# A change to a kernel

A Trainium2 kernel in Tile. Each change is traced through the code before it is run; then its result is given, and at the end why.

## The inputs

From the reference program:

~~~python
D_MODEL = 1024
BATCH = 1
SEQ = 512
DEPTH = 2
HEAD_DIM = 64
N_GROUP_HEADS = 4
GROUP_WIDTH = N_GROUP_HEADS * HEAD_DIM
MIX_WIDTH = 4 * GROUP_WIDTH
MLA_Q_RANK = 256
MLA_KV_RANK = 128
MLA_NOPE = 64
MLA_ROPE = 32
MLA_V = 64
SWA_KV_HEADS = 2
SWA_WINDOW = 128
IDX_HEADS = 8
IDX_DIM = 32
DSA_TOPK = 256
FOX_HEADS = 4
D_FF = 4 * D_MODEL
ROPE_THETA = 10000.0
Q_BLOCK = 128
EPS = 1e-6
IN_SPLITS = (
    MLA_Q_RANK, MLA_KV_RANK, MLA_ROPE,
    GROUP_WIDTH, SWA_KV_HEADS * HEAD_DIM, SWA_KV_HEADS * HEAD_DIM,
    GROUP_WIDTH, GROUP_WIDTH, GROUP_WIDTH, IDX_HEADS * IDX_DIM, IDX_DIM, IDX_HEADS,
    GROUP_WIDTH, GROUP_WIDTH, GROUP_WIDTH, FOX_HEADS,
)
IN_WIDTH = sum(IN_SPLITS)
DEPTH_2 = 1
HEADS_PER_GROUP = 8
ATTN_GROUPS = ((128, 1), (512, 4), (2048, 16))
N_GROUPS = len(ATTN_GROUPS)
N_ATTN_HEADS = N_GROUPS * HEADS_PER_GROUP
ATTN_WIDTH = HEADS_PER_GROUP * HEAD_DIM
QKV_WIDTH = N_GROUPS * 3 * ATTN_WIDTH
BLOCK = 128
POOL_WINDOWS = (2, 4, 8, 16)
def setup_inputs(seed=0):
    out = dict(first_inputs(seed))
    for name, value in second_inputs(seed + 1).items():
        if name != "x":
            out[name + "_2"] = value
    return out
def setup_inputs(seed=0):
    import zlib
    import numpy as np
    out = dict(_drawn_inputs(seed))
    spreads = {}
    factors = {'mla_q_norm': 8.0,
     'mla_kv_norm': 6.039,
     'swa_sinks': 8.0,
     'fox_b_f': 2.867,
     'norm_g_2': 3.683,
     'b_ada_2': 8.0,
     'pool_scale_2': 3.308}
    for name, (base, spread) in spreads.items():
        noise = np.random.default_rng([zlib.crc32(name.encode()), seed]).standard_normal(out[name].shape)
        drawn = base * np.exp(spread * noise) if base else spread * noise
        out[name] = __import__('jax').numpy.asarray(drawn.astype(out[name].dtype))
    for name, factor in factors.items():
        out[name] = (out[name] * factor).astype(out[name].dtype)
    return out
~~~

## The kernel

This version passes the check below. Parts that the changes do not touch are left out, as marked.

~~~python
import math
from contextlib import ExitStack
import numpy as np
import concourse.bass as bass
import concourse.tile as tile
from concourse import mybir
from concourse._compat import with_exitstack
from concourse.masks import make_identity
F32 = mybir.dt.float32
F32R = mybir.dt.float32r
AF = mybir.ActivationFunctionType
ALU = mybir.AluOpType
PSUM = bass.MemoryType.PSUM
DRAM = bass.MemoryType.DRAM
P = 128
S = 512
NB = S // P
D = 1024
KD = D // P
DFF = 4096
HALF = 512
NEG = -1.0e30
TAKEN = -3.0e38
# ... lines 24 to 32 stand in the diff
FULL = ((0,), (1, 3), (2,))
BAND = ((0, 2), (1, 3))
A_Q, A_KV, A_KR = 0, 256, 384
B_Q, B_K, B_V = 416, 672, 800
C_Q, C_K, C_V = 928, 1184, 1440
C_I, C_W = 1696, 1984
D_Q, D_K, D_V, D_F = 1992, 2248, 2504, 2760
IN_W = 2764
I_N = D_Q - C_I
QKV2, Z2, U2, ZP2, GA2, GP2 = 0, 4608, 5120, 5632, 6144, 7168
def f(ap):
    return ap.bitcast(F32)
def halves(ap):
    return ap[:, :HALF], ap[:, HALF:]
class Kern:
    def __init__(self, ctx, tc, t):
# ... lines 49 to 54 left out
        self.hp = E(tc.tile_pool(name="hp", bufs=1))
        self.wp = E(tc.tile_pool(name="wp", bufs=1))
        self.tmp = E(tc.tile_pool(name="tmp", bufs=1))
        self.small = E(tc.tile_pool(name="small", bufs=1))
        self.dram = E(tc.tile_pool(name="dram", bufs=1, space=DRAM))
        self.ps = E(tc.tile_pool(name="ps", bufs=2, space=PSUM))
# ... lines 61 to 64 left out
        self.x = self.xp.tile([P, NB, D], F32, tag="x", name="x")
# ... lines 66 to 69 left out
        self.lo_engine = nc.gpsimd
# ... lines 71 to 78 left out
    def name(self, s):
        self.n += 1
        return f"{s}_{self.n}"
    def psum(self, tag, cols=HALF):
        return self.ps.tile([P, cols], F32, tag=tag, name=self.name(tag), bufs=BANKS[tag])
    def scratch(self):
        return self.tmp.tile([P, D], F32, tag="tmp", name=self.name("tmp"), bufs=TMPS)
    def half(self):
        return self.tmp.tile([P, S], F32, tag="t2", name=self.name("t2"), bufs=HALVES)
    def stat(self, cols=16):
        return self.small.tile([P, 16], F32, tag="st", name=self.name("st"), bufs=11)[:, :cols]
# ... lines 90 to 113 left out
        hi = self.wp.tile([P, 1024], F32R, tag="whi", name=self.name("whi"), bufs=HIS)[:, :m]
# ... lines 115 to 126 left out
    def mm3(self, out, lhsT, rhs, first, last):
        mm = self.nc.tensor.matmul
        mm(out, lhsT[0], rhs[0], start=first, stop=False)
        mm(out, lhsT[0], rhs[1], start=False, stop=False)
        mm(out, lhsT[1], rhs[0], start=False, stop=last)
    def split(self, hi, lo, src, scale=None):
        if scale is None:
            self.nc.scalar.activation(hi, src, AF.Copy)
            self.nc.vector.tensor_tensor(lo, src, f(hi), ALU.subtract)
        else:
            self.nc.scalar.activation(hi, src, AF.Copy, scale=scale)
            self.nc.vector.scalar_tensor_tensor(lo, src, scale, f(hi), ALU.mult, ALU.subtract)
    def token_proj(self, hT, chunks, blk, cols):
        out = self.psum("acc")[:, :cols]
        kts = [(c, k) for c in chunks for k in range(c[0].shape[1])]
        for n, (c, k) in enumerate(kts):
            tok = slice(blk * P, (blk + 1) * P)
            self.mm3(
                out,
                (hT[0][:, n, tok], hT[1][:, n, tok]),
# ... lines 147 to 151 left out
    def feature_proj(self, hT, chunk, at, tag="acc"):
        out = self.psum(tag)
        kt = chunk[0].shape[1]
        for k in range(kt):
            self.mm3(
                out,
                (chunk[0][:, k, at : at + P], chunk[1][:, k, at : at + P]),
# ... lines 159 to 163 left out
    def rstd(self, ss, width):
        v = self.stat(ss.shape[1])
        self.nc.vector.tensor_scalar(v, ss, 1.0 / width, EPS, ALU.mult, ALU.add)
        return self.rsqrt(v)
    def rsqrt(self, v):
        nc = self.nc
        n = v.shape[1]
        y, a = self.stat(n), self.stat(n)
        nc.scalar.activation(a, v, AF.Ln)
        nc.scalar.activation(y, a, AF.Exp, scale=-0.5)
        nc.vector.tensor_tensor(a, y, y, ALU.mult)
        nc.vector.tensor_tensor(a, a, v, ALU.mult)
# ... lines 176 to 181 stand in the diff
        return r
    def new_hT(self):
        return (
            self.hp.tile([P, KD, S], F32R, tag="hTh", name=self.name("hTh")),
            self.hp.tile([P, KD, S], F32R, tag="hTl", name=self.name("hTl")),
        )
    def norm_to_hT(self, g):
# ... lines 189 to 198 stand in the diff
        self.turns += 1
        return self.psum(("tp", "tq", "tp")[self.turns % 3])
    def turn(self, hT, h, b):
        for q in range(2):
            pt = self.turn_bank()
            for k in range(4):
                at = (q * 4 + k) * P
                self.nc.tensor.transpose(pt[:, k * P : (k + 1) * P], h[:, at : at + P], self.ident)
            o = [t[:, q * 4 : q * 4 + 4, b * P : (b + 1) * P] for t in hT]
            self.split(o[0], o[1], pt.rearrange("p (k c) -> p k c", k=4))
    def rope(self, dst, src, tab, b):
        nc = self.nc
        H, d = src.shape[1], src.shape[2]
# ... lines 212 to 216 left out
        nc.vector.tensor_tensor(dst, src, full, ALU.mult)
        nc.vector.tensor_tensor(t[:, :, 0:h], src[:, :, h:d], lo_s, ALU.mult)
        nc.vector.tensor_tensor(t[:, :, h:d], src[:, :, 0:h], hi_s, ALU.mult)
        nc.gpsimd.tensor_tensor(dst, dst, t, ALU.add)
    def seg(self):
        return tuple(
            self.att.tile([P, 4, S], F32R, tag="seg", name=self.name("seg"), bufs=SEGS) for _ in range(2)
        )
    def new_v(self):
        return tuple(
            self.att.tile([P, NB, P], F32R, tag="v", name=self.name("v"), bufs=self.vbufs) for _ in range(2)
        )
# ... lines 229 to 236 stand in the diff
        offs, tot = [], 0
        for k0, n, _ in spans:
            offs.append(tot)
            tot += n
        pb = self.att.tile([P, 1280], F32, tag="p", name=self.name("p"), bufs=PBUFS)
        hd["p"], hd["at"] = pb, offs
        mx, sm, nm, rc = (self.astat() for _ in range(4))
        for i, (k0, n, mask) in enumerate(spans):
            sc = self.psum("sc")[:, :n]
            tok = slice(i * P, (i + 1) * P)
            self.mm3(
                sc, tuple(a[:, tok] for a in hd["q"]), tuple(a[:, k0 : k0 + n] for a in hd["k"]), True, True
# ... lines 249 to 251 left out
            nc.vector.tensor_tensor_reduce(
                out=pb[:, offs[i] : offs[i] + n], in0=sc, in1=mask, scale=1.0, scalar=TAKEN,
                op0=ALU.add, op1=ALU.max, accum_out=mx[:, i : i + 1],
            )
        if hd.get("sink") is not None:
            nc.vector.tensor_scalar(nm, mx, hd["sink"], -1.0, ALU.max, ALU.mult)
        else:
            nc.vector.tensor_scalar(nm, mx, -hd["scale"], None, ALU.mult)
        for i, (k0, n, _) in enumerate(spans):
            s = pb[:, offs[i] : offs[i] + n]
            nc.scalar.activation(
                s, s, AF.Exp, bias=nm[:, i : i + 1], scale=hd["scale"], accum_out=sm[:, i : i + 1]
            )
        if hd.get("sink") is not None:
            es = self.astat()
            nc.scalar.activation(es, nm, AF.Exp, bias=hd["sink"])
            nc.vector.tensor_tensor(sm, sm, es, ALU.add)
        nc.vector.reciprocal(rc, sm)
        for i, (k0, n, _) in enumerate(spans):
            s = pb[:, offs[i] : offs[i] + n]
            nc.scalar.activation(s, s, AF.Copy, scale=rc[:, i : i + 1])
    def new_pt(self):
        return self.att.tile([P, 2, S], F32R, tag="pt", name=self.name("pt"), bufs=self.pts)
    def mixed_pair(self, heads, v, order):
# ... lines 276 to 278 left out
        for x, hd in enumerate(heads):
            self.softmax(hd)
            spans = hd["spans"]
            pv = self.psum("pv")
            nmm = 0
            for group in order:
                pt = self.psum("tp")
                at, cols = 0, []
                for j in group:
                    who = [i for i, (k0, n, _) in enumerate(spans) if k0 <= j * P < k0 + n]
                    cols.append((j, at, who))
                    for i in who:
                        src = hd["at"][i] + j * P - spans[i][0]
                        nc.tensor.transpose(pt[:, at : at + P], hd["p"][:, src : src + P], self.ident)
                        at += P
                th = self.new_pt()
                self.split(th[:, 0, :at], th[:, 1, :at], pt[:, :at])
# ... lines 296 to 316 stand in the diff
                        n == len(mixes) - 1,
                    )
                xs = self.x[:, b, half * HALF : (half + 1) * HALF]
                self.nc.vector.tensor_tensor(xs, out, xs, ALU.add)
    def plan_layer(self, l):
        t, ch = self.t, self.chunk
        w_in = t["w_in"][l]
        plan = []
        def tok(a, z, kt):
            for k in range(0, KD, kt):
                plan.append(ch(w_in[k * P : min(k + kt, KD) * P, a:z]))
        def out(br):
            for half in range(2):
                plan.append(
                    ch(t["w_out"][l, br * 256 : (br + 1) * 256, half * HALF : (half + 1) * HALF])
                )
        for what in ORDER:
            if what == "L":
                tok(A_Q, B_Q, 2)
            elif what == "I":
                tok(C_I, D_Q, 3)
            elif what == "A":
                plan.append(ch(t["mla_w_uq"][l]))
                plan.append(ch(t["mla_w_ukv"][l]))
            elif what in "Z123":
                pass
            elif what == "B":
                for a in (B_Q, B_K):
                    tok(a, a + 256, 4)
            elif what == "C":
                for a in (C_Q, C_K, C_V):
                    tok(a, a + 256, 4)
            elif what == "D":
                for n in range(4):
                    plan.append(ch(w_in[:, D_Q + n * P : D_Q + (n + 1) * P]))
            elif what == "V":
                tok(D_V, IN_W, 3)
            else:
                out("abcd".index(what))
        for c in range(8):
            for n in range(4):
                a = c * HALF + n * P
                plan.append(ch(t["w_up"][l, :, a : a + P]))
                if l == 0 and 4 * c + n in range(4, 28):
                    part, k = divmod(4 * c + n - 4, KD)
# ... lines 362 to 386 left out
    def indexer(self, l, hT):
# ... lines 388 to 390 left out
        acc = self.att.tile([P, 256 + 384 + 512], F32, tag="dsa", name=self.name("dsa"), bufs=1)
# ... lines 392 to 397 left out
        def rotate(b):
            pj = self.token_proj(hT, chunks, b, I_N)
# ... lines 400 to 418 left out
    def index_scores(self, b):
# ... lines 420 to 426 left out
        qst = self.att.tile([P, 8, P], F32R, tag="pt", name=self.name("qst"), bufs=self.pts)
# ... lines 428 to 434 left out
        for h in range(8):
            sc = self.psum("sc")[:, :n]
            nc.tensor.matmul(sc, qst[:, h], kst[:, :n], start=True, stop=True)
            e = self.att.tile([P, S], F32, tag="bias", name=self.name("rel"), bufs=2)[:, :n]
# ... lines 439 to 442 left out
    def lagged(self, first, then):
        last = first(0)
        for b in range(1, NB + 1):
            now = first(b) if b < NB else None
            then(b - 1, last)
            last = now
    def topk(self, b):
        nc = self.nc
        at = self.tc.cur_priority
        self.tc.cur_priority = at + 20000
        a, n = self.dsa[b]
        for _ in range(TOPK // 8):
# ... lines 455 to 459 left out
    def roped(self, hT, ch, sg, at, take=None):
        nc = self.nc
        step = 2 if take else 1
        def rotate(b):
            pj = self.token_proj(hT, ch, b, 256)
# ... lines 465 to 467 left out
            self.rope(rv[:, ::step], pj[:, :n].rearrange("p (h c) -> p h c", c=64), self.rope64, b)
            if take:
                nc.gpsimd.tensor_copy(rv[:, 1::2], rv[:, ::2])
                take(b, pj[:, n:256])
            return r
        def turn(b, r):
            pt = self.psum("tq")[:, :256]
            for c in range(2):
                nc.tensor.transpose(pt[:, c * P : (c + 1) * P], r[:, c * P : (c + 1) * P], self.ident)
            o = [t[:, at : at + 2, b * P : (b + 1) * P] for t in sg]
            self.split(o[0], o[1], pt.rearrange("p (m c) -> p m c", m=2))
        self.lagged(rotate, turn)
    def layer(self, l, hT):
        mixed = {}
        for what in ORDER:
            if what == "L":
                self.latent_inputs(l, hT)
            elif what == "I":
                self.indexer(l, hT)
            elif what in "123":
                self.index_scores(int(what))
                self.topk(int(what))
            elif what == "A":
                self.lat += (self.weights(2),)
                mixed["a"] = [self.latent_pair(0)]
            elif what == "Z":
                mixed["a"].append(self.latent_pair(1))
            elif what == "B":
                mixed["b"] = self.window(l, hT)
            elif what == "C":
                mixed["c"] = self.selected(l, hT)
            elif what == "D":
                mixed["d"] = self.forgetting(l, hT)
# ... lines 501 to 507 stand in the diff
        g = self.half()[:, :384]
        nc.sync.dma_start(g[:, 0:256], t["mla_q_norm"][l].partition_broadcast(P))
        nc.sync.dma_start(g[:, 256:384], t["mla_kv_norm"][l].partition_broadcast(P))
        cT = [self.mix() for _ in range(3)]
        kr = self.att.tile([P, NB, 32], F32, tag="kr", name=self.name("kr"), bufs=1)
        ss = self.stat(2 * NB).rearrange("p (b k) -> p b k", b=NB)
        hs = [self.scratch() for _ in range(2)]
        part = (slice(0, 256), slice(256, 384))
        at = lambda b: hs[b // 2][:, b % 2 * 512 : b % 2 * 512 + 384]
        for b in range(NB):
            pj = self.token_proj(hT, ch, b, 416)
            c = at(b)
            nc.scalar.activation(c, pj[:, 0:384], AF.Copy)
            self.rope(kr[:, b].unsqueeze(1), pj[:, 384:416].unsqueeze(1), self.rope32, b)
            e = self.half()
            for k, cs in enumerate(part):
                nc.scalar.activation(e[:, cs], c[:, cs], AF.Square, accum_out=ss[:, b, k : k + 1])
        nc.vector.tensor_scalar(ss[:, :, 1], ss[:, :, 1], 2.0, None, ALU.mult)
        r = self.rstd(ss.rearrange("p b k -> p (b k)"), 256)
        for b in range(NB):
            c = at(b)
            for k, cs in enumerate(part):
                nc.vector.scalar_tensor_tensor(
                    c[:, cs], c[:, cs], r[:, 2 * b + k : 2 * b + k + 1], g[:, cs], ALU.mult, ALU.mult
# ... lines 532 to 535 left out
            tok = slice(b * P, (b + 1) * P)
            for k in range(3):
                self.split(cT[k][:, 0, tok], cT[k][:, 1, tok], pt[:, k * P : (k + 1) * P])
        self.lat = (cT, kr)
    def latent_pair(self, n):
# ... lines 541 to 544 left out
        def heads(b):
            tok = slice(b * P, (b + 1) * P)
# ... lines 547 to 552 left out
            qk = self.half()[:, :384].rearrange("p (h c) -> p h c", c=96)
            src = pq[:, :192].rearrange("p (h c) -> p h c", c=96)
# ... lines 555 to 561 left out
            src = pk[:, :256].rearrange("p (h c) -> p h c", c=128)
# ... lines 563 to 566 left out
        def turn(b, qk):
            pt = self.psum("tq")
            for c in range(4):
                nc.tensor.transpose(pt[0:96, c * P : (c + 1) * P], qk[:, c], self.ident)
            o = [x[0:96, :, b * P : (b + 1) * P] for x in sg]
            self.split(o[0], o[1], pt[0:96].rearrange("p (m c) -> p m c", m=4))
        self.lagged(heads, turn)
        return self.mixed_pair([dict(
            q=tuple(x[0:96, a] for x in sg), k=tuple(x[0:96, 2 + a] for x in sg), spans=self.full_spans,
            scale=96.0 ** -0.5,
        ) for a in range(2)], v, FULL)
    def two_pairs(self, sg, vs, order, **kw):
        out = []
        for n in range(2):
            heads = []
            for a in range(2):
                rows = slice(a * 64, a * 64 + 64)
# ... lines 584 to 588 left out
    def window(self, l, hT):
# ... lines 590 to 593 left out
        vs = [self.new_v() for _ in range(2)]
# ... lines 595 to 601 left out
        return self.two_pairs(
            sg, vs, BAND, spans=spans, scale=0.125, sink=lambda h: sink[:, h : h + 1]
        )
    def gated_values(self, l, hT):
        nc, t = self.nc, self.t
        ch = self.weights(3)
        vs = [self.new_v() for _ in range(2)]
# ... lines 609 to 612 left out
        for b in range(NB):
            pj = self.token_proj(hT, ch, b, 260)
# ... lines 615 to 620 left out
        nc.scalar.activation(a, a, AF.Exp, scale=-1.0)
# ... lines 622 to 635 left out
    def forgetting(self, l, hT):
        nc = self.nc
        sg = self.seg()
        for n in range(4):
            (c,) = self.weights()
            pj = self.feature_proj(hT, c, 0)
            self.split(sg[0][:, n], sg[1][:, n], pj, 0.125 if n < 2 else None)
        vs, cum, ncum = self.gated
        def spans(hh):
# ... lines 645 to 650 left out
            nrow = self.att.tile([P, S], F32, tag="nrow", name=self.name("nrow"), bufs=1)
            nc.scalar.copy(nrow, pr)
            def bias(i, m):
                o = self.att.tile([P, S], F32, tag="bias", name=self.name("bias"), bufs=2)[:, :m]
                nc.vector.scalar_tensor_tensor(
                    o, nrow[:, :m], cum[:, i, hh : hh + 1], self.causal[:, S - m :], ALU.add, ALU.add
                )
                return o
            return [(0, (i + 1) * P, bias) for i in range(NB)]
        return self.two_pairs(sg, vs, FULL, spans=lambda h: lambda: spans(h), scale=1.0)
    def selected(self, l, hT):
# ... lines 662 to 665 left out
        vs = [self.new_v() for _ in range(2)]
        for b in range(NB):
            pj = self.token_proj(hT, ch, b, 256)
            for n in range(2):
                self.put_v(vs[n], b, pj[:, n * P : (n + 1) * P].rearrange("p (h c) -> p h c", c=64))
        return self.two_pairs(sg, vs, FULL, spans=[(0, n, a) for a, n in self.dsa], scale=0.125)
    def first_tiles(self, hT, chunks):
        outs = [self.psum(("acc", "sc")[n // 2]) for n in range(len(chunks))]
        for half in range(2):
            cs = slice(half * 256, (half + 1) * 256)
            for out, c in zip(outs, chunks):
                for k in range(KD):
                    self.mm3(
                        out[:, cs], (c[0][:, k], c[1][:, k]), (hT[0][:, k, cs], hT[1][:, k, cs]),
                        k == 0, k == KD - 1,
                    )
        return outs
# ... lines 683 to 694 stand in the diff
                    (w,) = self.weights()
                    pj = self.feature_proj(hT, w, 0)
                a = self.fp.tile([P, 2, S], F32R, tag="act", name=self.name("act"), bufs=9)
                r = self.scratch()
                nc.scalar.activation(r[:, :S], pj, AF.Relu)
                nc.scalar.activation(a[:, 0], r[:, :S], AF.Square)
                nc.gpsimd.tensor_tensor(r[:, S:], r[:, :S], r[:, :S], ALU.mult)
                nc.vector.tensor_tensor(a[:, 1], r[:, S:], f(a[:, 0]), ALU.subtract)
                acts.append(a)
                if l == 0 and 4 * c + n in range(4, 28):
                    self.modulation(*divmod(4 * c + n - 4, KD))
            def group(b, half, ws):
                out = self.psum(("acc", "sc")[b % 2])
                tok = slice(b * P, (b + 1) * P)
                for n, a in enumerate(acts):
                    w = ws[n // 2]
                    self.mm3(
                        out, (a[:, 0, tok], a[:, 1, tok]), (w[0][:, n % 2], w[1][:, n % 2]), n == 0, n == 3
                    )
                xs = self.x[:, b, half * HALF : (half + 1) * HALF]
                nc.vector.tensor_tensor(xs, out, xs, ALU.add)
            if c == 7:
                self.lo_engine = nc.gpsimd
# ... lines 718 to 726 left out
    def first(self):
        tc, t = self.tc, self.t
        with ExitStack() as es:
# ... lines 730 to 733 left out
            for l in range(2):
                with ExitStack() as e2:
                    self.att = e2.enter_context(tc.tile_pool(name=f"att{l}", bufs=1))
# ... lines 737 to 747 left out
    def ffn_row(self, ap):
        r = self.fp.tile([P, D], F32, tag="row", name=self.name("row"), bufs=3)
        self.nc.sync.dma_start(r, ap.partition_broadcast(P))
        return r
    def between(self):
        nc, fp = self.nc, self.fp
        rows = [self.ffn_row(r) for r in (self.t["final_norm"], self.mod[1])]
        shift = self.small.tile([P, KD], F32, tag="shift", name="shift")
        nc.sync.dma_start(shift, self.mod[0].rearrange("(k p) -> p k", p=P))
        self.v1 = self.small.tile([P, NB], F32, tag="v1", name="v1")
# ... lines 758 to 772 stand in the diff
                nc.vector.scalar_tensor_tensor(h[:, cs], x[:, cs], r, rows[1][:, cs], ALU.mult, ALU.mult)
                pt = self.turn_bank()
                for k in range(4):
                    at = q * HALF + k * P
                    nc.tensor.transpose(pt[:, k * P : (k + 1) * P], h[:, at : at + P], self.ident)
                for k in range(4):
                    at = q * 4 + k
                    hi, lo = (t[:, at, b * P : (b + 1) * P] for t in hT)
                    src, s = pt[:, k * P : (k + 1) * P], shift[:, at : at + 1]
                    nc.scalar.activation(hi, src, AF.Identity, bias=s)
                    nc.vector.scalar_tensor_tensor(lo, src, s, f(hi), ALU.add, ALU.subtract)
        return hT
    def modulation(self, part, k):
        nc, t, ap = self.nc, self.t, self.fp
        (w,) = self.weights()
        if part == 0 and k == 0:
            self.mod = self.dram.tile([3, D], F32, tag="mod", name="mod")
# ... lines 790 to 794 left out
        if k == 0:
            self.ada = ap.tile([P, D], F32, tag="ada", name=f"ada{part}", bufs=1)
            nc.vector.tensor_scalar(self.ada, w, c, None, ALU.mult)
        else:
            nc.vector.scalar_tensor_tensor(self.ada, w, c, self.ada, ALU.mult, ALU.add)
        if k < KD - 1:
            return
        parts = [ap.tile([P, D], F32R, tag="ada_s", name=f"ada_s{part}_{i}", bufs=2) for i in range(2)]
        self.split(parts[0], parts[1], self.ada)
        row = ap.tile([2, D], F32, tag="ada_row", name=f"ada_row{part}", bufs=1)
        b = ap.tile([2, D], F32, tag="ada_b", name=f"ada_b{part}", bufs=1)
        nc.sync.dma_start(b[0:1], t["b_ada_2"][0:1, part * D : (part + 1) * D])
        for half in range(2):
            cs = slice(half * HALF, (half + 1) * HALF)
            o = self.psum("tp")
# ... lines 810 to 817 left out
    def bias_tables(self):
# ... lines 819 to 821 left out
        with self.tc.tile_pool(name="bias", bufs=1) as bp:
# ... lines 823 to 833 left out
            for g, (a, n) in enumerate(((0, 384), (384, 256), (640, 256))):
                src = tb[g * 8 : g * 8 + 8, a : a + n]
# ... lines 836 to 838 left out
    def bias_tile(self, h):
        o = self.b2()
        at = 0
        for g, n in enumerate((256, 128, 128)):
            base = self.bt[g * 8 + h, 0:1, P - 1 : P]
            src = bass.AP(tensor=base.tensor, offset=base.offset, ap=[[383, P], [1, n]])
# ... lines 845 to 847 left out
    def plan_second(self):
# ... lines 849 to 852 left out
        def pair(hp):
            plan.append(cols(Z2 + hp * P))
            for g, which in HEADS2:
                plan.append(cols(QKV2 + g * 1536 + which * 512 + hp * P))
# ... lines 857 to 867 left out
        for n in range(8 + GATES):
            if n >= GATES:
                plan.append(br("w_attn_br_2", n - GATES))
            if n < 8:
                plan += [cols(GP2 + n * P), br("w_pool_br_2", n), cols(GA2 + n * P)]
        for half in range(2):
            for k in range(4):
                plan.append(
                    ch(t["w_out_2"][0, k * 256 : (k + 1) * 256, half * HALF : (half + 1) * HALF])
                )
        return plan
    def sigmoid(self, dst, src):
        nc = self.nc
        nc.scalar.activation(dst, src, AF.Exp, scale=-1.0)
        nc.vector.tensor_scalar(dst, dst, 1.0, None, ALU.add)
        nc.vector.reciprocal(dst, dst)
    def b2(self):
        return self.att.tile([P, S], F32, tag="b2", name=self.name("b2"), bufs=B2S)
    def new_qk(self):
        return self.att.tile([P, 2, S], F32R, tag="qk", name=self.name("qk"), bufs=QKS)
    def silu(self, src):
        o, e = self.b2(), self.b2()
        self.nc.scalar.copy(o, src)
# ... lines 891 to 896 stand in the diff
        if hp == 0:
            ready = self.first_tiles(hT, self.weights(FIRST))
        def proj():
            if ready:
                return ready.pop(0)
            (c,) = self.weights()
            return self.feature_proj(hT, c, 0)
        sz = self.silu(proj())
        qk, vs = {}, {}
        for g, which in HEADS2:
# ... lines 907 to 912 stand in the diff
                qk[g, which] = o
                continue
            vT = self.half()
            nc.scalar.copy(nat(vT), perm(pj))
            v = self.new_v()
            pt = self.psum("tq")
            for b in range(NB):
                nc.tensor.transpose(pt[:, b * P : (b + 1) * P], vT[:, b * P : (b + 1) * P], self.ident)
            self.split(v[0], v[1], pt.rearrange("p (b c) -> p b c", b=NB))
            vs[g] = v
        return sz, qk, vs
    def pair_attention(self, hp, sz, qk, vs):
        nc = self.nc
        st = self.att.tile([P, NB, 4], F32, tag="st0", name=self.name("st0"), bufs=2)
        st1 = self.att.tile([P, 2, 2, 2, NB], F32, tag="st1", name=self.name("st1"), bufs=2)
        bias = [self.bias_tile(2 * hp + a) for a in range(2)]
# ... lines 929 to 965 stand in the diff
        nc.sync.dma_start(sp, dr.rearrange("(l c) (a k) -> l c a k", c=4, a=2))
        ms = self.att.tile([P, 3, 2, NB], F32, tag="ms", name=self.name("ms"), bufs=2)
        m0 = sp[:, :, :, 0].rearrange("p c a -> p a c")
        d0 = sp[:, :, :, 1].rearrange("p c a -> p a c")
        M, den, w = (
            self.att.tile([P, 2, NB], F32, tag=k, name=self.name(k), bufs=2) for k in ("M", "den", "wd")
        )
        nc.vector.tensor_tensor(M, st1[:, 0, :, 0], st1[:, 1, :, 0], ALU.max)
        nc.vector.tensor_tensor(M, M, m0, ALU.max)
        nc.vector.tensor_tensor(ms[:, 0], m0, M, ALU.subtract)
        nc.vector.tensor_tensor(ms[:, 1], st1[:, 0, :, 0], M, ALU.subtract)
        nc.vector.tensor_tensor(ms[:, 2], st1[:, 1, :, 0], M, ALU.subtract)
        nc.scalar.activation(ms, ms, AF.Exp)
        nc.vector.tensor_tensor(den, ms[:, 0], d0, ALU.mult)
        for g in range(2):
            nc.vector.tensor_tensor(w, ms[:, g + 1], st1[:, g, :, 1], ALU.mult)
            nc.vector.tensor_tensor(den, den, w, ALU.add)
        nc.vector.reciprocal(den, den)
        for g in range(3):
            nc.vector.tensor_tensor(ms[:, g], ms[:, g], den, ALU.mult)
        dr = self.dram.tile([S, 2], F32, tag="x1", name=self.name("x1"), bufs=2)
        f0p = self.att.tile([P, NB, 2], F32, tag="f0p", name=self.name("f0p"), bufs=2)
        nc.vector.tensor_copy(f0p, ms[:, 0].rearrange("p a c -> p c a"))
        nc.sync.dma_start(dr.rearrange("(l c) a -> l c a", c=4), f0p)
        f0 = self.att.tile([P, NB, 2], F32, tag="f0", name=self.name("f0"), bufs=2)
        nc.sync.dma_start(f0, dr.rearrange("(b p) a -> p b a", p=P))
        turn = lambda t: t.rearrange("p (l c) -> p l c", c=4)
        for a in range(2):
            pv = self.psum("pv")
            pvc = pv.rearrange("p (c l) -> p c l", c=4)
            for g in (1, 2, 0):
                for i in range(NB):
                    at = starts[g][i]
                    fac = f0[:, i, a : a + 1] if g == 0 else ms[:, g, a, i : i + 1]
                    e = pbs[a][:, at : at + width(g, i)]
                    nc.scalar.activation(e, e, AF.Copy, scale=fac)
                if g:
                    pt = self.psum("tp")
                    for i in range(NB):
                        at = starts[g][i]
                        nc.tensor.transpose(pt[:, i * P : (i + 1) * P], pbs[a][:, at : at + P], self.ident)
                    th = self.new_pt()
# ... lines 1008 to 1014 stand in the diff
                    at = 0
                    for j in js:
                        for i in range(j, min(j + 2, NB)):
                            src = starts[0][i] + (0 if i > j or i == 0 else P)
                            nc.tensor.transpose(pt[:, at : at + P], pbs[a][:, src : src + P], self.ident)
                            at += P
                    for x, z in ((0, 2 * P), (2 * P, at)) if at < S else ((0, S),):
                        h = (z - x + 2 * P - 1) // (2 * P)
                        to = [th[:, y, x:z].rearrange("p (h c l) -> p h c l", h=h, c=4) for y in range(2)]
                        self.split(to[0], to[1], pt[:, x:z].rearrange("p (h l c) -> p h c l", h=h, c=4))
# ... lines 1025 to 1036 stand in the diff
        nc = self.nc
        u = self.b2()
        (c,) = self.weights()
        nc.scalar.copy(u, self.feature_proj(hT, c, 0))
        s = u
        for i in range(g + 1):
            w = 1 << i
            z = self.b2()
            nc.gpsimd.tensor_copy(z[:, 0:w], s[:, 0:w])
            nc.gpsimd.tensor_tensor(z[:, w:], s[:, w:], s[:, : S - w], ALU.add)
# ... lines 1047 to 1050 left out
        pl = self.tmp.tile([P, 2, S], F32R, tag="tmp", name=self.name("pl"), bufs=TMPS)
        self.split(pl[:, 0], pl[:, 1], u)
        (c,) = self.weights()
        return pl, self.silu(self.feature_proj(hT, c, 0))
    def pool_mix(self, g, pl, sz):
        (w,) = self.weights()
        o = self.psum("acc")
        self.mm3(o, (w[0][:, 0], w[1][:, 0]), (pl[:, 0], pl[:, 1]), True, True)
        self.nc.vector.scalar_tensor_tensor(sz, o, self.psc[:, g : g + 1], sz, ALU.mult, ALU.mult)
        self.split(self.azp[0][:, g], self.azp[1][:, g], sz)
    def gates(self, n, hT):
        both = (self.b2(), self.b2()) if n % 2 else halves(self.scratch())
# ... lines 1063 to 1070 left out
    def second(self, hT):
        nc, t, tc = self.nc, self.t, self.tc
        xs = self.dram.tile([S, D], F32, tag="xs", name="xs")
        for b in range(NB):
            nc.sync.dma_start(xs[b * P : (b + 1) * P, :], self.x[:, b])
        aza = self.xp.tile([P, 2, 4, S], F32R, tag="x", name="aza")
        self.aza = (aza[:, 0], aza[:, 1])
        with tc.tile_pool(name="att2", bufs=1) as self.att:
            self.vbufs, self.pts = V2S, PT2
            azp = self.att.tile([P, 2, 4, S], F32R, tag="azp", name="azp")
            self.azp = (azp[:, 0], azp[:, 1])
            self.psc = self.att.tile([P, 4], F32, tag="psc", name="psc")
            nc.sync.dma_start(self.psc, t["pool_scale_2"][0].rearrange("(g p) -> p g", p=P))
            self.short = self.att.tile([P, 4, 16], F32, tag="short", name="short")
            nc.sync.dma_start(self.short, t["c_short"].partition_broadcast(P))
            self.pair_attention(0, *self.pair_inputs(0, hT))
            last = None
            for g in (3, 2, 1, 0):
                now = self.pool_inputs(g, hT)
                if last:
                    self.pool_mix(g + 1, *last)
                last = now
            for hp in range(1, 4):
                pair = self.pair_inputs(hp, hT)
                if hp == 1:
                    self.pool_mix(0, *last)
                self.pair_attention(hp, *pair)
            mg, ready = [], []
            for n in range(8 + GATES):
                if n >= GATES:
                    (c,) = self.weights()
# ... lines 1102 to 1108 stand in the diff
                    ready.append(self.gates(n, hT))
            xb = self.hp.tile([P, NB, D], F32, tag="hTh", name="xb")
            rows = self.hp.tile([P, 4, D], F32, tag="hTl", name="rows")
            gate, fg = rows[:, 0], rows[:, 1]
            nc.sync.dma_start(gate, self.mod[2].partition_broadcast(P))
            nc.sync.dma_start(fg, t["final_g_2"].partition_broadcast(P))
            for b in range(NB):
                nc.sync.dma_start(xb[:, b], xs[b * P : (b + 1) * P, :])
            ss = self.att.tile([P, NB, 2], F32, tag="ss", name="ss")
            r1 = self.rsqrt(self.v1)
            for half in range(2):
                ws = self.weights(4)
                cs = slice(half * HALF, (half + 1) * HALF)
                for b in range(NB):
                    out = self.psum(("acc", "sc")[b % 2])
                    tok = slice(b * P, (b + 1) * P)
                    for k in range(8):
                        w = ws[k // 2]
                        self.mm3(
                            out, (mg[k][:, 0, tok], mg[k][:, 1, tok]), (w[0][:, k % 2], w[1][:, k % 2]),
                            k == 0, k == 7,
                        )
                    y = self.scratch()
                    nc.vector.tensor_tensor(y[:, :HALF], out, gate[:, cs], ALU.mult)
                    nc.vector.scalar_tensor_tensor(
                        xb[:, b, cs], xb[:, b, cs], r1[:, b : b + 1], y[:, :HALF], ALU.mult, ALU.add
                    )
                    nc.scalar.activation(
                        y[:, HALF:], xb[:, b, cs], AF.Square, accum_out=ss[:, b, half : half + 1]
                    )
                    if half == 1:
                        s1 = self.stat(1)
                        nc.vector.tensor_tensor(s1, ss[:, b, 0:1], ss[:, b, 1:2], ALU.add)
                        r = self.rstd(s1, D)
                        for h in range(2):
                            c = slice(h * HALF, (h + 1) * HALF)
# ... lines 1145 to 1176 left out
    for at, width, top, dil, sub in ((0, 384, 255, 1, 1), (384, 256, 127, 4, 1), (640, 256, 127, 16, 4)):
# ... lines 1178 to 1212 left out
~~~

## The check

Each version is built for the chip and then run in the instruction-level simulator with its race detector on. The run must end, and the outputs must be finite and agree with the reference within bounds. A version can fail by a data race, a semaphore race, a deadlock, NaN or inf, wrong values, a read of memory that it has not written, or a refusal by the build. The simulator fills memory that was never written with NaN and refuses most reads of bytes that still belong to an earlier tile. Tile gives a tile its slot at its first write; tiles of one tag take their slots in the order in which the code first writes them, while other ready work may be reordered; a deadlock over slots is found when the kernel is built. The race detector takes semaphore waits and drains, with what follows from them, as order. Queue order serves between TensorE's matmuls and transposes, except in the row-tile case below; on another engine it does not order a compute instruction's write after an earlier compute instruction's read, whatever the distance. It also counts as data races, when nothing orders them, two engines on one PSUM bank and 32-partition quadrant, reads included; two matmuls from different row tiles of one tiling mode into one bank and quadrant; and two Pool instructions in which different Q7 cores both read or both write the same 16 partitions, the cores being counted from each operand's start partition. A wait on an engine's compute instruction covers its earlier compute instructions. Most reads of SBUF or PSUM bytes last written under another tensor's name are refused, padding included.

## Change 1, to the kernel above

~~~diff
--- before.py
+++ after.py
@@ -24,9 +24,9 @@
 EPS = 1e-6
 TOPK = 128
 SEGS, MIXES, PBUFS, PTS, VS = 4, 4, 3, 2, 8
-QKS, V2S, PB2, B2S, GATES, PT2 = 8, 8, 2, 8, 4, 2
+QKS, V2S, PB2, B2S, GATES, PT2 = 5, 8, 2, 8, 4, 2
 AHEAD, RAWS, HIS, TMPS, HALVES = 2, 3, 4, 3, 4
-FIRST = 3
+FIRST, KZS = 3, 2
 ORDER = "LI123AZVDCaBdcb"
 BANKS = {"acc": 2, "tq": 1, "tp": 2, "sc": 2, "pv": 1}
 HEADS2 = ((0, 0), (0, 1), (1, 0), (1, 1), (2, 0), (2, 1), (1, 2), (2, 2), (0, 2))
@@ -176,6 +176,8 @@
         nc.vector.tensor_scalar(a, a, -0.5, 1.5, ALU.mult, ALU.add)
         nc.vector.tensor_tensor(y, y, a, ALU.mult)
         return y
+    def squares(self, dump, src, ms):
+        self.nc.scalar.activation(dump, src, AF.Square, scale=D ** -0.5, accum_out=ms)
     def row(self, ap):
         r = self.scratch()
         self.nc.sync.dma_start(r, ap.partition_broadcast(P))
@@ -189,10 +191,16 @@
         nc = self.nc
         hT = self.new_hT()
         for b in range(NB):
-            h, ss = self.scratch(), self.stat(1)
-            nc.scalar.activation(h, self.x[:, b], AF.Square, accum_out=ss)
-            r = self.rstd(ss, D)
-            nc.vector.scalar_tensor_tensor(h, self.x[:, b], r, g, ALU.mult, ALU.mult)
+            h, ms = self.scratch(), self.stat(2)
+            for q in range(2):
+                cs = slice(q * HALF, (q + 1) * HALF)
+                self.squares(h[:, cs], self.x[:, b, cs], ms[:, q : q + 1])
+            v = self.stat(1)
+            nc.vector.tensor_scalar(v, ms[:, 0:1], ms[:, 1:2], EPS, ALU.add, ALU.add)
+            r = self.rsqrt(v)
+            for q in range(2):
+                cs = slice(q * HALF, (q + 1) * HALF)
+                nc.vector.scalar_tensor_tensor(h[:, cs], self.x[:, b, cs], r, g[:, cs], ALU.mult, ALU.mult)
             self.turn(hT, h, b)
         return hT
     def turn_bank(self):
@@ -229,8 +237,8 @@
     def put_v(self, v, b, src):
         o = [t[:, b].rearrange("p (h c) -> p h c", c=64) for t in v]
         self.split(o[0], o[1], src)
-    def pv(self, out, v, j, th, first, last):
-        self.mm3(out, tuple(x[:, j] for x in v), th, first, last)
+    def pv(self, out, v, x, j, th, first, last):
+        self.mm3(out[0:64], tuple(y[:, j, x * 64 : x * 64 + 64] for y in v), th, first, last)
     def softmax(self, hd):
         nc = self.nc
         spans = hd["spans"] = hd["spans"]() if callable(hd["spans"]) else hd["spans"]
@@ -296,21 +304,21 @@
                 for j, a, who in cols:
                     w = len(who) * P
                     self.pv(
-                        pv[:, who[0] * P : who[0] * P + w], v, j,
+                        pv[:, who[0] * P : who[0] * P + w], v, x, j,
                         (th[:, 0, a : a + w], th[:, 1, a : a + w]), nmm == 0, nmm == total - 1,
                     )
                     nmm += 1
             rows = slice(x * 64, x * 64 + 64)
-            self.split(m[rows, 0], m[rows, 1], pv[rows])
+            self.split(m[rows, 0], m[rows, 1], pv[0:64])
         return m
     def mix(self):
         return self.att.tile([P, 2, S], F32R, tag="mix", name=self.name("mix"), bufs=MIXES)
-    def w_out(self, mixes):
+    def w_out(self, mixes, tags=("acc",)):
         cs = self.weights(2)
         for b in range(NB):
             tok = slice(b * P, (b + 1) * P)
             for half, c in enumerate(cs):
-                out = self.psum("acc")
+                out = self.psum(tags[b % len(tags)])
                 for n, m in enumerate(mixes):
                     self.mm3(
                         out, (m[:, 0, tok], m[:, 1, tok]), (c[0][:, n], c[1][:, n]), n == 0,
@@ -501,7 +509,7 @@
             elif what == "V":
                 self.gated_values(l, hT)
             else:
-                self.w_out(mixed[what])
+                self.w_out(mixed[what], ("acc", "sc") if what == ORDER[-1] else ("acc",))
     def latent_inputs(self, l, hT):
         nc, t = self.nc, self.t
         ch = self.weights(4)
@@ -683,12 +691,12 @@
     def ffn(self, l):
         nc = self.nc
         hT = self.norm_to_hT(self.row(self.t["norm2"][l]))
-        self.lo_engine = nc.vector
         for c in range(8):
             acts, ready = [], []
             for n in range(4):
                 if c == 0 and n == 0:
                     ready = self.first_tiles(hT, self.weights(2))
+                    self.lo_engine = nc.vector
                 if ready:
                     pj = ready.pop(0)
                 else:
@@ -758,15 +766,16 @@
         hT = self.new_hT()
         for b in range(NB):
             x, h = self.x[:, b], fp.tile([P, D], F32, tag="nh", name=self.name("nh"), bufs=3)
-            ss, v1 = self.stat(2), self.v1[:, b : b + 1]
-            nc.scalar.activation(h, x, AF.Square, accum_out=ss[:, 0:1])
-            eng = nc.vector if b == NB - 1 else nc.gpsimd
-            eng.tensor_tensor(x, x, rows[0], ALU.mult)
-            nc.scalar.activation(h, x, AF.Square, accum_out=ss[:, 1:2])
-            nc.vector.tensor_scalar(v1, ss[:, 0:1], 1.0 / D, EPS, ALU.mult, ALU.add)
-            v = self.stat(1)
-            nc.vector.tensor_scalar(v, v1, EPS, None, ALU.mult)
-            nc.vector.scalar_tensor_tensor(v, ss[:, 1:2], 1.0 / D, v, ALU.mult, ALU.add)
+            ms, v, v1 = self.stat(4), self.stat(1), self.v1[:, b : b + 1]
+            for q in range(2):
+                cs = slice(q * HALF, (q + 1) * HALF)
+                self.squares(h[:, cs], x[:, cs], ms[:, q : q + 1])
+                eng = nc.vector if b == NB - 1 else nc.gpsimd
+                eng.tensor_tensor(x[:, cs], x[:, cs], rows[0][:, cs], ALU.mult)
+                self.squares(h[:, cs], x[:, cs], ms[:, 2 + q : 3 + q])
+            nc.vector.tensor_scalar(v1, ms[:, 0:1], ms[:, 1:2], EPS, ALU.add, ALU.add)
+            nc.vector.scalar_tensor_tensor(v, v1, EPS, ms[:, 2:3], ALU.mult, ALU.add)
+            nc.vector.tensor_tensor(v, v, ms[:, 3:4], ALU.add)
             r = self.rsqrt(v)
             for q in range(2):
                 cs = slice(q * HALF, (q + 1) * HALF)
@@ -891,6 +900,8 @@
         self.sigmoid(e, o)
         self.nc.vector.tensor_tensor(o, o, e, ALU.mult)
         return o
+    def head_rows(self, a):
+        return slice(a * 64, a * 64 + 64)
     def pair_inputs(self, hp, hT):
         nc = self.nc
         ready = []
@@ -907,6 +918,14 @@
             perm = (lambda a: a) if g == 0 else (lambda a: a.rearrange("p (l c) -> p c l", c=4))
             nat = (lambda a: a) if g == 0 else (lambda a: a.rearrange("p (c l) -> p c l", c=4))
             pj = proj()
+            if g and which == 1:
+                o = self.att.tile([P, 2, 2, S], F32R, tag="kz", name=self.name("kz"), bufs=KZS)
+                for a in range(2):
+                    rows, other = self.head_rows(a), self.head_rows(1 - a)
+                    nc.gpsimd.memset(f(o[other, :, a]), 0.0)
+                    self.split(nat(o[rows, 0, a]), nat(o[rows, 1, a]), perm(pj[rows]))
+                qk[g, which] = o
+                continue
             if which < 2:
                 o = self.new_qk()
                 self.split(nat(o[:, 0]), nat(o[:, 1]), perm(pj), 0.125 if which == 0 else None)
@@ -929,37 +948,45 @@
         pbs = [self.att.tile([P, 1920], F32, tag="p", name=self.name("p"), bufs=PB2) for _ in range(2)]
         starts = ([0, 128, 384, 640], [896 + i * P for i in range(NB)], [1408 + i * P for i in range(NB)])
         width = lambda g, i: 2 * P if g == 0 and i else P
-        for g in range(3):
+        m_to = [[st[:, :, 2 * a] for a in range(2)]] + [[st1[:, g, a, 0] for a in range(2)] for g in range(2)]
+        d_to = [[st[:, :, 2 * a + 1] for a in range(2)]] + [[st1[:, g, a, 1] for a in range(2)] for g in range(2)]
+        def logits(g, a, i, sc):
+            at, n = starts[g][i], width(g, i)
+            m = bias[a][:, 256 - n : 256] if g == 0 else bias[a][:, 128 + g * P : 256 + g * P]
+            nc.vector.tensor_tensor_reduce(
+                out=pbs[a][:, at : at + n], in0=sc, in1=m, scale=1.0, scalar=TAKEN,
+                op0=ALU.add, op1=ALU.max, accum_out=m_to[g][a][:, i : i + 1],
+            )
+        def exps(g, a):
+            nm = self.stat(NB)
+            nc.vector.tensor_scalar(nm, m_to[g][a], -1.0, None, ALU.mult)
+            for i in range(NB):
+                s = pbs[a][:, starts[g][i] : starts[g][i] + width(g, i)]
+                nc.scalar.activation(
+                    s, s, AF.Exp, bias=nm[:, i : i + 1], accum_out=d_to[g][a][:, i : i + 1]
+                )
+        for a in range(2):
+            rows = self.head_rows(a)
+            for i in range(NB):
+                n = width(0, i)
+                sc = self.psum("sc")[:, :n]
+                self.mm3(
+                    sc, tuple(qk[0, 0][rows, x, i * P : (i + 1) * P] for x in range(2)),
+                    tuple(qk[0, 1][rows, x, (i + 1) * P - n : (i + 1) * P] for x in range(2)), True, True,
+                )
+                logits(0, a, i, sc)
+            exps(0, a)
+        for g in (1, 2):
+            q, k = qk[g, 0], qk[g, 1]
+            for i in range(NB):
+                tok = slice(i * P, (i + 1) * P)
+                sc = self.psum("sc")[:, : 2 * P]
+                part = [sc[:, a * P : (a + 1) * P] for a in range(2)]
+                self.mm3(sc, (q[:, 0, tok], q[:, 1, tok]), (k[:, 0, :, tok], k[:, 1, :, tok]), True, True)
+                for a in range(2):
+                    logits(g, a, i, part[a])
             for a in range(2):
-                rows = slice(a * 64, a * 64 + 64)
-                pb = pbs[a]
-                q = tuple(qk[g, 0][rows, i] for i in range(2))
-                k = tuple(qk[g, 1][rows, i] for i in range(2))
-                nm = self.stat(NB)
-                if g == 0:
-                    m_to = [st[:, i, 2 * a : 2 * a + 1] for i in range(NB)]
-                    d_to = [st[:, i, 2 * a + 1 : 2 * a + 2] for i in range(NB)]
-                else:
-                    m_to = [st1[:, g - 1, a, 0, i : i + 1] for i in range(NB)]
-                    d_to = [st1[:, g - 1, a, 1, i : i + 1] for i in range(NB)]
-                for i in range(NB):
-                    n, at = width(g, i), starts[g][i]
-                    k0 = (i + 1) * P - n
-                    m = bias[a][:, 256 - n : 256] if g == 0 else bias[a][:, 128 + g * P : 256 + g * P]
-                    sc = self.psum("sc")[:, :n]
-                    tok = slice(i * P, (i + 1) * P)
-                    self.mm3(
-                        sc, tuple(x[:, tok] for x in q), tuple(x[:, k0 : k0 + n] for x in k), True, True
-                    )
-                    nc.vector.tensor_tensor_reduce(
-                        out=pb[:, at : at + n], in0=sc, in1=m, scale=1.0, scalar=TAKEN,
-                        op0=ALU.add, op1=ALU.max, accum_out=m_to[i],
-                    )
-                mm = st[:, :, 2 * a] if g == 0 else st1[:, g - 1, a, 0]
-                nc.vector.tensor_scalar(nm, mm, -1.0, None, ALU.mult)
-                for i in range(NB):
-                    s = pb[:, starts[g][i] : starts[g][i] + width(g, i)]
-                    nc.scalar.activation(s, s, AF.Exp, bias=nm[:, i : i + 1], accum_out=d_to[i])
+                exps(g, a)
         dr = self.dram.tile([S, 4], F32, tag="x0", name=self.name("x0"), bufs=2)
         nc.sync.dma_start(dr.rearrange("(b p) k -> p b k", p=P), st)
         sp = self.att.tile([P, NB, 2, 2], F32, tag="sp", name=self.name("sp"), bufs=2)
@@ -1008,7 +1035,7 @@
                     self.split(th[:, 0], th[:, 1], pt)
                     for i in range(NB):
                         c = slice(i * P, (i + 1) * P)
-                        self.pv(pv[:, c], vs[g], i, (th[:, 0, c], th[:, 1, c]), g == 1 and i == 0, False)
+                        self.pv(pv[:, c], vs[g], a, i, (th[:, 0, c], th[:, 1, c]), g == 1 and i == 0, False)
                     continue
                 for js in ((0, 2), (1, 3)):
                     pt, th = self.psum("tp"), self.new_pt()
@@ -1025,12 +1052,12 @@
                     for y, j in enumerate(js):
                         w = min(2 * P, S - j * P)
                         self.pv(
-                            pvc[:, :, j * 32 : j * 32 + w // 4], vs[0], j,
+                            pvc[:, :, j * 32 : j * 32 + w // 4], vs[0], a, j,
                             [th[:, x, y * 2 * P : y * 2 * P + w] for x in range(2)], False, j == 3,
                         )
             rows = slice(a * 64, a * 64 + 64)
             nc.vector.tensor_tensor(
-                turn(sz[rows]), pv[rows].rearrange("p (c l) -> p l c", c=4), turn(sz[rows]), ALU.mult
+                turn(sz[rows]), pv[0:64].rearrange("p (c l) -> p l c", c=4), turn(sz[rows]), ALU.mult
             )
         self.split(self.aza[0][:, hp], self.aza[1][:, hp], sz)
     def pool_inputs(self, g, hT):
@@ -1102,7 +1129,7 @@
                     p, a = ready[n - GATES]
                     nc.vector.tensor_tensor(a, self.feature_proj(self.aza, c, 0), a, ALU.mult)
                     nc.gpsimd.tensor_tensor(a, a, p, ALU.add)
-                    m = self.new_qk()
+                    m = self.new_qk() if len(mg) < QKS else self.new_pt()
                     self.split(m[:, 0], m[:, 1], a)
                     mg.append(m)
                 if n < 8:
~~~

### Trace

1. The diff, hunk by hunk.
 - Constants: `QKS` goes from 8 to 5, `KZS = 2` is new, `PT2` stays 2.
 - `squares`: a Square activation with scale D**-0.5 and an accumulator output.
 - `norm_to_hT`: sums of squares in two halves through tag "st", with `h` as dump.
 - `pv`: now takes a head index, uses 64 columns of V and writes `out[0:64]`.
 - `mixed_pair`: reads `pv[0:64]` into rows x*64.
 - `w_out`: gains `tags`; the last branch alternates banks "acc" and "sc".
 - `ffn`: `lo_engine = nc.vector` moves behind the first weights.
 - `between`: half-row squares, `ms = self.stat(4)`.
 - `pair_inputs`: keys of groups 1 and 2 go to a new tag "kz", [P,2,2,S], zero-padded by a Pool memset.
 - `pair_attention`: scores rewritten, with one 256-column product for both heads in groups 1 and 2; the PV calls and the final multiply use partitions 0-63.
 - `second`: `m` comes from `new_qk` or `new_pt`.

2. Norm hunks. (x/32)^2 summed over two halves is the mean square. The tensor_scalar adds the [P,1] pointer `ms[:, 1:2]` and then the immediate EPS, both fp32. Stat tiles per block are `ms`, `v`, `y`, `a`: four, as before (`ss`, `v`, `y`, `a`), against 11 slots. `ms[:, 0:1]` and `ms[:, 1:2]` are each written by an `accum_out` before the add. In `between`, v = v1*EPS + ms2 + ms3, where the removed lines had v1*EPS + ss1/D. The values match, and the half-row products cover columns 0-511 and 512-1023. Nothing is read unwritten.

3. Does `pv` still give each head its values? `y[:, j, x * 64 : x * 64 + 64]` is 64 stationary columns, so M = 64 and the output is partitions 0-63. For x = 1 this is head 1's V, now on partitions 0-63 instead of 64-127, and the readers take `pv[0:64]`. The first matmul's start flag clears quadrants 0 and 1 of the bank, exactly the quadrants written. In `split(m[rows, 0], m[rows, 1], pv[0:64])` with x = 1, the subtract reads PSUM from partition 0 and SBUF from 64. The Trainium skill puts the different-quadrant hazard on two SBUF inputs of one VectorE instruction; here only one input is in SBUF. The final multiply `turn(sz[rows])` with `pv[0:64]` has the same form. The output `pvc[...][0:64]` keeps its 4 by w/4 pattern.

4. `w_out` with "sc": `tags[b % 2]` gives acc, acc (b=0, both halves), sc, sc (b=1), and so on. Each tag has 2 banks, and each tile is released by the add into `xs`. The earlier "sc" tiles belong to softmaxes written before in the code. `ORDER[-1]` is "b", so "B" does not match. No cycle arises here.

5. `lo_engine`: only the engine that makes the low halves of a few weight chunks changes, and Tile derives the dependencies.

6. The kz tile. For a = 0 the memset writes `o[64:128, :, 0]` and the splits write `o[0:64, 0, 0]` and `o[0:64, 1, 0]`; a = 1 is the mirror. Together these cover all 128 partitions of both halves for both heads. Are two Pool memsets in conflict across Q7 cores? Their byte ranges are disjoint (partitions 64-127 of head 0, partitions 0-63 of head 1). A later pair's memset into the same slot repeats the same start partition, so the same core meets the same 16 partitions. Memset through `f(...)` writes 0.0, exact in either view; whether a builder check objects to it is not shown.

7. Scores. `mm3(sc, (q hi, q lo), (k[:, 0, :, tok], k[:, 1, :, tok]))` contracts 128 rows. For columns 0-127 rows 64-127 of k are zero, so head 0 results; columns 128-255 give head 1. The free size is 2*128 = 256, matching `sc`. `logits` reads `part[a]`, and accumulates into `m_to[g][a][:, i : i + 1]`: for g = 0 `st[:, i, 2a]`, else `st1[:, g-1, a, 0, i]`, the addresses of the removed lists. Group 0 keeps K = 64 row tiles per head; a reused "sc" bank waits for the previous DVE read, so within one bank head 1's row tile cannot overlap head 0's.

8. Slots of "qk" in the pair phase. Per pair the tiles are (0,0), (0,1), (1,0), (2,0): four, within 5. "kz" has (1,1) and (2,1): two, within 2. The next pair's tiles wait for scores that the code issues earlier, in `pair_attention(hp)`. No cycle there.

9. Slots in the mixing phase. Lines: `for n in range(8 + GATES)` with GATES = 4, and under `if n >= GATES` `m = self.new_qk() if len(mg) < QKS else self.new_pt()`, then `mg.append(m)`. n runs 4 to 11, so eight tiles are made.
 - len(mg) = 0: `new_qk`, slot 1 of 5.
 - len(mg) = 4 (n = 8): `new_qk`, slot 5 of 5.
 - len(mg) = 5 (n = 9): `new_pt`, slot 1.
 - len(mg) = 6 (n = 10): `new_pt`, slot 2.
 - len(mg) = 7 (n = 11): `new_pt`, a third tile.
 `new_pt` uses `bufs=self.pts`, and `second` sets `self.vbufs, self.pts = V2S, PT2`, with PT2 the last entry of `5, 8, 2, 8, 4, 2`, that is 2. So 5 + 2 = 7 slots stand for 8 tiles. Before, QKS = 8 held all eight.

10. Can any mg tile be released before the eighth is written? All are last read in the closing loop: `for k in range(8)` with `mg[k][:, 0, tok]`, for both halves and all b. The last reader of mg[5] is half 1, b 3, k 5. The split that first writes mg[7] must wait for that reader (or mg[6]'s). Yet half 0, b 0 already reads mg[7] at k = 7, as does every group of half 0, and the evacuations, the bank reuse and half 1's matmuls follow such reads. So mg[7]'s write waits for mg[5]'s release, which waits for a matmul group behind a read of mg[7]. The cycle holds in every order, because tiles of one tag take slots in code order and all eight are live together.

11. Space. Tag "qk" loses 3 * 4 KiB, "kz" adds 2 * 8 KiB, a net 4 KiB per partition in `att2`. The total cannot be formed, since pools and tags are left out; a refusal for space is possible but not indicated.

12. Weighing. Steps 2 to 8 leave no fault. The riskiest unproved points are the F32 memset of an F32R tile and the 4 KiB of growth. The fault of steps 9 and 10 is certain on any schedule: eight live tiles on seven slots. The forecast is a deadlock over the "pt" slots, to be found when the kernel is built, at the eighth `m` in `second`.

Verdict before the run: it deadlocks (chance of passing: 3 in 100).

### Result

The version deadlocked.

~~~text
DeadlockException: Deadlock detected!
Tile pt_3030_16960 (needed by I-16961, InstActivation from kernel.py::134) is waiting for a slot of tag 'pt' of pool 'att2' (bufs=2); all of that tag's slots are held by pt_3020_16912, pt_3025_16936.
Tile acc_3057_17128 (needed by I-17129, InstMatmult from kernel.py::129) is waiting for a slot of tag 'acc' of pool 'ps' (bufs=2); all of that tag's slots are held by acc_3045_17004, acc_3049_17062.
Tile sc_3063_17173 (needed by I-17174, InstMatmult from kernel.py::129) is waiting for a slot of tag 'sc' of pool 'ps' (bufs=2); all of that tag's slots are held by sc_3047_17033, sc_3051_17091.
Tile whi_3055_17124 (needed by I-17126, InstActivation from kernel.py::117) is waiting for a slot of tag 'whi' of pool 'wp' (bufs=4); all of that tag's slots are held by whi_3037_16988, whi_3040_16994, whi_3043_17000, whi_3053_17120.
If the tiles on a line above must be live at the same time, raise bufs= for their tag or give some of them another tag.
  line 1236, in kernel: with tile.TileContext(nc, schedule_with_timeline_sim=True) as tc:
~~~

## Trying a fix

Steps 9 and 10 found this fault: pt_3030_16960 is mg[7], and the holders pt_3020_16912 and pt_3025_16936 are mg[5] and mg[6]. An eighth slot is missing. The "kz" slots, idle after the last pair, supply it without enlarging `att2`.

~~~diff
--- before.py
+++ after.py
@@ -1130,5 +1130,8 @@
                     nc.vector.tensor_tensor(a, self.feature_proj(self.aza, c, 0), a, ALU.mult)
                     nc.gpsimd.tensor_tensor(a, a, p, ALU.add)
-                    m = self.new_qk() if len(mg) < QKS else self.new_pt()
+                    if len(mg) < QKS + PT2:
+                        m = self.new_qk() if len(mg) < QKS else self.new_pt()
+                    else:
+                        m = self.att.tile([P, 2, 2, S], F32R, tag="kz", name=self.name("mz"), bufs=KZS)[:, 0]
                     self.split(m[:, 0], m[:, 1], a)
                     mg.append(m)
~~~

Five "qk", two "pt" and one "kz" slot hold all eight tiles, and the last pair's scores release "kz" without needing `mg`. No space is added. The deadlock may have hidden a second fault: the `nc.gpsimd.memset` from partition 64 counts its Q7 cores from there, so it puts other cores on partitions 64-127 than a full-height Pool instruction does. Step 6 weighed only the memsets against each other. That risk is considerable. Chance of passing: 50 in 100.

The patched version passed the check.

The run confirms the eighth slot: the patched version builds and passes the check, though it was not run on a chip. The patch cures the fault and keeps the whole change. mg[7] uses half of an 8 KiB "kz" slot. Raising PT2 to 3 is another place, untried and 4 KiB larger. The Pool memset, left as it was, drew no race report; that risk did not show in this check.

## Why change 1 failed

The rule, from code and message: tiles of one tag that live together need that many slots, since, once all the tag's slots are held, a new tile gets one only when an earlier tile is released. Before the change `m = self.new_qk()` with QKS = 8 gave every entry of `mg` its own slot, so no write of an `m` had to wait for the closing loop.

On a chip. The build stops while the instructions are being ordered, so no program exists and nothing reaches a chip.

The trace in hindsight. Steps 9 and 10 decided it, and they hold.

Step 4 gives the earlier "sc" tiles to softmaxes alone, which is too narrow: `index_scores` and the feed-forward's `group` take that tag too. The patched version keeps the new `w_out` and builds, so no deadlock arises there. Step 5 rests on left-out lines. The patched version keeps the F32 memset on the F32R "kz" tile and passes, which settles that doubt of step 6 for this check. Step 6 compared the memsets only with each other, not with full-height Pool instructions; the check reported no race there. The patched version keeps every slot count and tile size of the failing one, so its pass also settles step 11's doubt over space: the 4 KiB fit, although the total still cannot be formed from the printed lines.

To carry over. When a change lowers a tag's slot count and spills a list of tiles onto a second tag, count for each tag the tiles on it that must be live at once, and compare that count with the tag's own slots.
